# A change to a kernel

A Trainium2 kernel in raw Bass. Each change is traced through the code before it is run; then its result is given, and at the end why.

## The inputs

From the reference program:

~~~python
D_MODEL = 1024
BATCH = 1
SEQ = 1024
DEPTH = 2
CHUNK = 64
N_MEM = 256
Q_BLOCK = 128
RMS_EPS = 1e-6
S5_WIDTH = 512
S5_GROUP = 16
S5_GROUPS = S5_WIDTH // S5_GROUP
S5_STATE = 64
S5_DT_MIN = 1e-3
S5_DT_MAX = 1e-1
MLA_HEADS = 8
MLA_NOPE = 64
MLA_ROPE = 32
MLA_QK = MLA_NOPE + MLA_ROPE
MLA_V = 64
MLA_WIDTH = MLA_HEADS * MLA_V
MLA_Q_LORA = 256
MLA_KV_LORA = 128
ROPE_BASE = 10000.0
M2_INNER = 2 * D_MODEL
M2_HEADDIM = 64
M2_HEADS = M2_INNER // M2_HEADDIM
M2_GROUPS = 4
M2_STATE = 128
M2_CONV = 4
M2_CHUNK = 128
M2_CONV_DIM = M2_INNER + 2 * M2_GROUPS * M2_STATE
M2_DT_MIN = 1e-3
M2_DT_MAX = 1e-1
MEM_HEADS = 4
MEM_HD = 128
MEM_WIDTH = MEM_HEADS * MEM_HD
N_EVEN = (DEPTH + 1) // 2
N_ODD = DEPTH // 2
EVEN_SPLITS = (S5_WIDTH, S5_WIDTH, MLA_Q_LORA, MLA_KV_LORA, MLA_ROPE, MLA_WIDTH, MEM_WIDTH, MEM_WIDTH)
EVEN_IN = sum(EVEN_SPLITS)
EVEN_OUT = S5_WIDTH + MLA_WIDTH + MEM_WIDTH
ODD_SPLITS = (M2_INNER, M2_CONV_DIM, M2_HEADS, MEM_WIDTH, MEM_WIDTH)
~~~

The reference program's inputs, by name, type and shape:

~~~text
x: float32 [1, 1024, 1024]
mem: float32 [1, 256, 1024]
positions: int32 [1, 1024]
norm_g: float32 [2, 1024]
mem_norm_g: float32 [2, 1024]
mem_w_kv: float32 [2, 1024, 1024]
mem_q_norm_g: float32 [2, 128]
mem_k_norm_g: float32 [2, 128]
ev_w_in: float32 [1, 1024, 2976]
ev_w_out: float32 [1, 1536, 1024]
s5_a_re: float32 [1, 32, 64]
s5_a_im: float32 [1, 32, 64]
s5_log_dt: float32 [1, 32]
s5_b_re: float32 [1, 32, 64, 16]
s5_b_im: float32 [1, 32, 64, 16]
s5_c_re: float32 [1, 32, 16, 64]
s5_c_im: float32 [1, 32, 16, 64]
s5_d: float32 [1, 512]
s5_glu_w: float32 [1, 512, 512]
s5_glu_b: float32 [1, 512]
mla_q_a_norm_g: float32 [1, 256]
mla_w_uq: float32 [1, 256, 768]
mla_kv_a_norm_g: float32 [1, 128]
mla_w_ukv: float32 [1, 128, 1024]
mla_q_norm_g: float32 [1, 96]
mla_k_norm_g: float32 [1, 96]
od_w_in: float32 [1, 1024, 6176]
od_w_out: float32 [1, 2560, 1024]
m2_conv_w: float32 [1, 4, 3072]
m2_conv_b: float32 [1, 3072]
m2_dt_bias: float32 [1, 32]
m2_a_log: float32 [1, 32]
m2_d: float32 [1, 32]
m2_norm_g: float32 [1, 2048]
~~~

## The kernel

This version passes the check below. Parts that the changes do not touch are left out, as marked.

~~~python
import math
from contextlib import ExitStack
import concourse.bass as bass
import numpy as np
from concourse import mybir
F32 = mybir.dt.float32
F32R = mybir.dt.float32r
I32 = mybir.dt.int32
ALU = mybir.AluOpType
ACT = mybir.ActivationFunctionType
X = mybir.AxisListType.X
P = 128
D = 1024
S = 1024
TT = S // P
KD = D // P
NM = 256
MT = NM // P
EPS = 1e-6
UC = 256
UE = 2048
SG, SC, SP_, L = 32, 16, 64, 8
NB = S // L
GQ = 8
NQ = SG // GQ
MH, NOPE, ROPE, QK, VD = 8, 64, 32, 96, 64
HR = ROPE // 2
QL, KL_ = 256, 128
HEADS, HD, GRP, NS, CONV = 32, 64, 4, 128, 4
INNER = 2048
HG = HEADS // GRP
GW = INNER // GRP
AH, AD = 4, 128
EV = dict(u=0, za=512, cq=1024, ckv=1280, kr=1408, zb=1440, qm=1952, zm=2464)
OD = dict(z=0, xs=2048, b=4096, c=4608, dt=5120, qm=5152, zm=5664)
NSLOT = 3
TWO_PI = 2 * math.pi
PI_A = 6.28125
PI_B = float(np.float32(np.round((TWO_PI - PI_A) * 2.0**21) / 2.0**21))
PI_C = float(np.float32(TWO_PI - PI_A - PI_B))
MAGIC = 1.5 * 2.0**23
PI_LOW = 3.1415925
SMALL = [
# ... lines 44 to 46 left out
class Plan:
    def __init__(self):
# ... lines 49 to 54 left out
        for layer in range(2):
            self.jobs(("mT", layer), MT)
            for i, name in enumerate(KV_UNITS):
                self.unit((layer, name), 1)
                for t in (2 * i, 2 * i + 1):
                    self.jobs(("xT", layer, t), 1)
            self.jobs(("kT", layer), 1)
            if layer:
                self.unit((1, "dt"), 1)
            for half in range(2):
                self.unit((layer, f"q{half}"), 2)
                if layer and not half:
                    self.jobs(("dtT",), 1)
                self.unit((layer, f"zm{half}"), 2)
                self.jobs(("qss", layer, half), 1)
                self.attention(("mem", layer, half))
                if layer and not half:
                    self.jobs(("cs",), 1)
                self.unit((layer, f"om{half}"), TT)
            if layer == 0:
                self.unit((0, "u0"), 2)
                self.unit((0, "u1"), 2)
                for q in range(NQ):
                    self.jobs(("s5", q), 4)
                    self.unit((0, S5_UNITS[q]), 2)
                    self.jobs(("s5y", q), 1)
                self.unit((0, "zb0"), 2)
                self.jobs(("krT",), 1)
                self.unit((0, "zb1"), 2)
                self.jobs(("glu",), NQ)
                self.jobs(("lss",), 1)
                for half in range(2):
                    self.unit((0, f"oa{half}"), TT)
                for p in range(4):
                    self.jobs(("qkv", p), TT)
                    self.jobs(("qkT", p), 4)
                    self.attention(("mla", p))
                    if p % 2:
                        self.unit((0, f"ob{p // 2}"), TT)
            else:
                self.unit((1, "bc0"), 2)
                for g in range(GRP):
# ... lines 97 to 112 left out
                    for half in range(2):
                        self.jobs(("yT", g, half), TT // 2)
                        self.unit((1, f"oc{g}{half}"), TT)
    def jobs(self, key, count):
        self.base[key] = self.n
        self.n += count
    def unit(self, key, count):
        self.base[key] = self.n
        self.n += count
        self.unit_last[len(self.units)] = self.n - 1
        self.units.append(key)
    def unit_of_jobs(self, key, last):
        self.unit_last[len(self.units)] = last
        self.units.append(key)
    def unit_of_gates(self, key, last):
        self.gate_last[len(self.units)] = last
        self.units.append(key)
    def attention(self, key):
        for step in range(2 * TT + 5):
            for what, i in attention_steps(step):
                if what in ("S", "PT", "TR"):
                    self.att[key + (what, i)] = self.n
                    self.n += 1
KV_UNITS = ("k0", "k1", "v0", "v1")
S5_UNITS = ("za0", "za1", "cq", "ckv")
Z_BEFORE = 4
Z_AFTER = (2, 1, 2, 1, 2, 1, 2, 1)
def z_jobs_after(c):
    n0 = Z_BEFORE + sum(Z_AFTER[:c])
    n1 = n0 + Z_AFTER[c]
    return range(n0 // 2, n1 // 2)
def attention_steps(step):
    out = []
    if step < 2 * TT:
        out.append(("S", step))
    if 0 <= step - 1 < 2 * TT:
        out.append(("PT", step - 1))
    if 0 <= step - 2 < 2 * TT:
        out.append(("PV", step - 2))
    if 0 <= step - 4 < 2 * TT and (step - 4) % 2 == 1:
        out.append(("TR", (step - 4) // 2))
    return out
def build(nc, a, out):
    plan = Plan()
    J = plan.base
    UNIT = {key: n for n, key in enumerate(plan.units)}
    with ExitStack() as ctx:
        arena_base = (nc.sbuf_base + 31) // 32 * 32
        def at(name, offset, shape, dt=F32):
            return nc.alloc_sbuf_tensor_at(name, [P] + list(shape), dt, offset=arena_base + offset)
        KB = 1024
# ... lines 164 to 167 left out
        RAW = at("RAW", 96 * KB, [UE])
        H = at("H", 104 * KB, [TT, D])
        SCR = 136 * KB
        CON = 200 * KB
        def scr(name, kb, shape, dt=F32):
            return at(name, SCR + int(kb * KB), shape, dt)
        small, o = {}, CON
        nsm = sum(n for _, n in SMALL)
        SM = at("SM", CON, [nsm])
# ... lines 177 to 182 left out
        def small_at(name, shape, offset=None):
            nonlocal o
            n = int(np.prod(shape))
            if offset is None:
                offset = (o + 31) // 32 * 32
                o = offset + n * 4
            keep[name] = at(name, offset, shape)
            return keep[name]
# ... lines 191 to 216 left out
        GB = scr("GB", 0, [D])
        XS = [scr(f"XS{i}", 4 + 4 * i, [D]) for i in range(2)]
        JUNK = scr("JUNK", 12, [D])
        MEM = scr("MEM", 16, [MT, D])
        GBM = scr("GBM", 24, [D])
        MTh = scr("MTh", 28, [KD, NM], F32R)
        MTl = scr("MTl", 36, [KD, NM], F32R)
        KM = scr("KM", 44, [MT, AH * AD])
        KSQ = scr("KSQ", 48, [MT, AH * AD])
        VM = scr("VM", 52, [MT, AH * AD])
        KTM = scr("KTM", 56, [AH, NM])
        k_ss = scr("k_ss", 60, [MT * AH])
        k_rs = scr("k_rs", 60.5, [MT * AH])
        QTM = scr("QTM", 0, [2, S])
        QSQ = scr("QSQ", 8, [2, S])
        ZM = scr("ZM", 16, [TT, UC])
        YTMh = scr("YTMh", 24, [2, S], F32R)
        YTMl = scr("YTMl", 32, [2, S], F32R)
        PM = [scr(f"PM{i}", 40 + i, [NM]) for i in range(2)]
        PTM = [scr(f"PTM{i}", 42 + i, [MT, P]) for i in range(2)]
        YM = [scr(f"YM{i}", 44 + i, [2 * AD]) for i in range(2)]
        UT = scr("UT", 0, [NQ, L, NB])
        U = scr("U", 16, [GQ, NB])
        TM = scr("TM", 20, [GQ, P])
        VA = scr("VA", 24, [GQ, P])
        VB = scr("VB", 28, [GQ, P])
        YB = scr("YB", 24, [GQ, NB])
        RR = scr("RR", 28, [GQ, NB])
        EA = scr("EA", 32, [GQ, P])
        EB = scr("EB", 36, [GQ, P])
        CO = scr("CO", 40, [GQ, NB])
        SI = scr("SI", 44, [GQ, NB])
        G = scr("G", 48, [GQ, 2 * L - 1, SC])
        R1 = scr("R1", 48, [GQ, NB])
        R2 = scr("R2", 52, [GQ, NB])
        X1 = scr("X1", 56, [SG, SC])
        X2 = scr("X2", 58, [SG, SC])
        CA = scr("CA", 60, [SG, SC])
        CB = scr("CB", 62, [SG, SC])
        B1 = scr("B1", 16, [SG, SC])
        B2 = scr("B2", 18, [SG, SC])
        s5s = {n: scr(f"s5_{n}", 20 + 0.125 * i, [SG]) for i, n in enumerate(
            ("ar", "ai", "dt", "ard", "ang", "mag", "sin", "cos", "den", "nre", "t1", "t2", "fre", "fim",
             "t3", "t4"))}
        XT4 = scr("XT4", 22, [SG, SC])
        GW_ = scr("GW_", 48, [4, 512])
        ZA = at("ZA", 104 * KB, [NQ, L, NB])
        CQH = at("CQH", 120 * KB, [2, S])
        CKVH = at("CKVH", 128 * KB, [S])
        KRTH = at("KRTH", 132 * KB, [S])
        YIN = at("YIN", 132 * KB, [S])
        YAh = at("YAh", 0, [NQ, S], F32R)
        YAl = at("YAl", 16 * KB, [NQ, S], F32R)
        YP = at("YP", 32 * KB, [NQ, S])
        CQ = scr("CQ", 16, [2, S])
        CKV = scr("CKV", 40, [S])
        KR = scr("KR", 63, [TT, ROPE])
        KRO = small_at("KRO", [TT, ROPE], offset=layer_small)
        WUQ = scr("WUQ", 0, [2, MH * QK])
        WUKV = scr("WUKV", 6, [MH * (NOPE + VD)])
        ZB = scr("ZB", 24, [TT, 512])
        SQL = at("SQL", 48 * KB, [3, S])
        KRS = scr("KRS", 56, [TT, ROPE])
        cosT = scr("cosT", 57, [TT, HR])
        sinT = scr("sinT", 57.5, [TT, HR])
        ANG = scr("ANG", 58, [TT, HR])
        ANG2 = scr("ANG2", 58.5, [TT, HR])
        ANG3 = scr("ANG3", 59, [TT, HR])
        POS = scr("POS", 59.5, [TT], I32)
        POSF = scr("POSF", 59.5 + 0.03125, [TT])
        INV = scr("INV", 59.5625, [HR])
# ... lines 288 to 291 left out
        GQB = scr("GQB", 60.5, [QK])
        GKB = scr("GKB", 61, [QK])
        YL = [scr(f"YL{i}", 62 + 0.5 * i, [P]) for i in range(2)]
        QR = at("QR", 0 * KB, [TT, 2, QK])
        KV = at("KV", 6 * KB, [TT, 2, NOPE + VD])
        SQ = at("SQ", 14 * KB, [TT, 2, QK])
        KF = at("KF", 20 * KB, [TT, 2, QK])
        RT = at("RT", 26 * KB, [TT, 2, HR])
        RT2 = at("RT2", 27 * KB, [TT, 2, HR])
        QT = at("QT", 28 * KB, [2, S])
        KT = at("KT", 36 * KB, [2, S])
        PL = [at(f"PL{i}", (44 + 4 * i) * KB, [S]) for i in range(2)]
        PTL = [at(f"PTL{i}", (52 + 4 * i) * KB, [TT, P]) for i in range(2)]
        QKS = scr("QKS", 61.5, [2, TT * 2])
        KRT = scr("KRT", 44, [S])
# ... lines 307 to 312 left out
        XR = [scr(f"XR{i}", 4.125 * i, [CONV - 1 + S]) for i in range(2)]
        XC = scr("XC", 8.25, [S])
        ZC = scr("ZC", 0, [TT, GW])
        XM = scr("XM", 16, [TT, GW])
        BT = scr("BT", 32, [S])
        CT = scr("CT", 36, [S])
        BM = scr("BM", 40, [TT, P])
        MD = scr("MD", 44, [HG, P])
# ... lines 321 to 323 left out
        XD = scr("XD", 51, [GW])
        XW = scr("XW", 53, [GW])
        HS = scr("HS", 55, [GW])
        T1 = scr("T1", 57, [GW])
        T2 = scr("T2", 59, [GW])
        CBM = scr("CBM", 61, [P])
        ycs = scr("ycs", 61.5, [TT])
        ycr = scr("ycr", 61.625, [TT])
        GNB = scr("GNB", 62, [GW])
        YCh = scr("YCh", 32, [2, S], F32R)
        YCl = scr("YCl", 40, [2, S], F32R)
        DTT = scr("DTT", 60, [S])
        DTA = scr("DTA", 46, [TT, HEADS])
        DTB = scr("DTB", 47, [TT, HEADS])
        DTC = scr("DTC", 51, [TT, HEADS])
        DTD = scr("DTD", 48, [TT, HEADS])
        ABC = scr("ABC", 49, [HEADS])
        DBB = scr("DBB", 49.25, [HEADS])
        PS = ctx.enter_context(nc.psum_tensor("PS", [P, NSLOT + 1, 1024], F32))
        def slot(j):
            return PS[:, j % NSLOT, :]
        def sem(name):
            return ctx.enter_context(nc.semaphore(name))
# ... lines 347 to 380 left out
        g_ready, e_ready, rin_ready = sem("g_ready"), sem("e_ready"), sem("rin_ready")
# ... lines 382 to 400 left out
        def full(j):
            return slot_full[j % NSLOT], j // NSLOT + 1
        def drained(j):
            return slot_free[j % NSLOT], j // NSLOT + 1
        def used(n):
            if n in plan.gate_last:
                m = plan.gate_last[n]
                return z_full[m % 2], m // 2 + 1
            return full(plan.unit_last[n])
        def filled(j):
            return slot_full[j % NSLOT]
        def emptied(j):
            return slot_free[j % NSLOT]
        class Sees:
            def __init__(self):
                self.value = {}
            def __call__(self, s, by=1):
                self.value[s.name] = self.value.get(s.name, 0) + by
                return self.value[s.name]
        pe_sees, act_sees, pool_sees, dve_sees, sp_sees = (Sees() for _ in range(5))
# ... lines 421 to 425 left out
        TRI3 = ((0, 0), (0, 1), (1, 0))
        def plain_mm(pe, o, lhsT, rhs, start=True, stop=True):
            return pe.matmul(o, lhsT, rhs, start=start, stop=stop)
        @block.tensor
        def _(pe):
            def acquire(j):
                if j >= NSLOT:
                    pe.wait_ge(slot_free[j % NSLOT], j // NSLOT)
            def unit_begin(key):
                pe.wait_ge(w_lo, pe_sees(w_lo))
                u = UNIT[key] % 2
                return (Wh[u], Wl[u]), J[key]
            def unit_feature(key, n=UC, xt=(XTh, XTl)):
                w, j = unit_begin(key)
                wv = [x[:, 0:KD * n].rearrange("p (k n) -> p k n", k=KD) for x in w]
                for f in range((n + P - 1) // P):
                    acquire(j + f)
                    for half in range(2):
                        for k in range(KD):
                            for c, (p, q) in enumerate(TRI3):
                                ins = pe.matmul(slot(j + f)[:, half * 512:half * 512 + 512],
                                                wv[p][:, k, f * P:f * P + P],
                                                xt[q][:, k, half * 512:half * 512 + 512],
                                                start=(k == 0 and c == 0), stop=(k == KD - 1 and c == 2))
                    ins.then_inc(filled(j + f), 1)
# ... lines 451 to 479 left out
            def transposes(j, sources):
                acquire(j)
                for i, src in enumerate(sources):
                    n = src.shape[1]
                    ins = pe.transpose(slot(j)[0:n, i * P:i * P + P], src, ident)
                ins.then_inc(filled(j), 1)
            def attention(key, qt, kt, v, p_sb, pt_sb, y_sb, nk, kdim, vd):
                A = att_index[key]
# ... lines 488 to 517 left out
            def narrow_feature(j, w, c0, n, width):
                wv = [x[:, 0:KD * width].rearrange("p (k n) -> p k n", k=KD) for x in w]
                acquire(j)
                for half in range(2):
                    for k in range(KD):
                        for c, (p, q) in enumerate(TRI3):
                            ins = pe.matmul(slot(j)[0:n, half * 512:half * 512 + 512], wv[p][:, k, c0:c0 + n],
                                            (XTh, XTl)[q][:, k, half * 512:half * 512 + 512],
                                            start=(k == 0 and c == 0), stop=(k == KD - 1 and c == 2))
                ins.then_inc(filled(j), 1)
            def narrow_turn(j, src, n):
                acquire(j)
                for t in range(TT):
                    ins = pe.transpose(slot(j)[:, t * n:t * n + n], src[0:n, t * P:t * P + P], ident[0:n, 0:n])
                ins.then_inc(filled(j), 1)
            def mem_part(layer):
# ... lines 534 to 548 left out
                for half in range(2):
# ... lines 550 to 569 left out
                    if layer and not half:
# ... lines 571 to 573 left out
                        dflat = dav[:, :, :].rearrange("p t h -> p (t h)")
                        pe.matmul(slot(j)[:, 0:TT * HEADS], tri, dflat, start=True, stop=True)
                        pe.matmul(slot(j)[:, 512:512 + TT * HEADS], small["ones"].to_broadcast([P, P]), dflat,
                                  start=True, stop=True).then_inc(filled(j), 1)
                    pe.wait_ge(*drained(plan.att["mem", layer, half, "TR", TT - 1]))
                    unit_out((layer, f"om{half}"), [(YTMh[:, f, :], YTMl[:, f, :]) for f in range(2)])
# ... lines 580 to 583 left out
            for q in range(NQ):
                j = J["s5", q]
                pe.wait_ge(g_ready, pe_sees(g_ready))
                acquire(j)
                for g in range(GQ):
                    ins = pe.transpose(slot(j)[:, g * P:g * P + P],
                                       G[:, g, 0:L, :].rearrange("p s c -> p (s c)"), ident)
                ins.then_inc(filled(j), 1)
                acquire(j + 1)
                for g in range(GQ):
                    for t in range(L):
                        ins = pe.matmul(slot(j + 1)[:, g * P + t * SC:g * P + t * SC + SC],
                                        G[:, g, L - 1 - t:2 * L - 1 - t, :].rearrange("p s c -> p (s c)"),
                                        CA[:, GQ * q + g, :], start=True, stop=True)
                ins.then_inc(filled(j + 1), 1)
                pe.wait_ge(*drained(j))
                pe.wait_ge(u_in, pe_sees(u_in, 16 * L))
                for n, v in ((2, VA), (3, VB)):
                    acquire(j + n)
                    for g in range(GQ):
                        ins = pe.matmul(slot(j + n)[:, g * P:g * P + P], v[:, g, :], U[:, g, :],
                                        start=True, stop=True)
                    ins.then_inc(filled(j + n), 1)
                if S5_UNITS[q] == "ckv":
                    w, ju = unit_begin((0, "ckv"))
                    narrow_feature(ju, w, 0, P, P + ROPE)
                    narrow_feature(ju + 1, w, P, ROPE, P + ROPE)
                else:
                    unit_feature((0, S5_UNITS[q]))
                pe.wait_ge(rin_ready, pe_sees(rin_ready))
                pe.wait_ge(*drained(j + 1))
                jy = J["s5y", q]
                acquire(jy)
                for g in range(GQ):
                    o = slot(jy)[:, g * P:g * P + P]
                    pe.matmul(o, TM[:, g, :], U[:, g, :], start=True, stop=False)
                    pe.matmul(o[:, 1:NB], EA[:, g, :], R1[:, g, 0:NB - 1], start=False, stop=False)
                    ins = pe.matmul(o[:, 1:NB], EB[:, g, :], R2[:, g, 0:NB - 1], start=False, stop=True)
                ins.then_inc(filled(jy), 1)
            unit_token((0, "zb0"))
# ... lines 624 to 677 left out
            def x_job(g, f):
                j = J["x", g, f]
                acquire(j)
                for half in range(2):
                    for k in range(KD):
                        for c, (p, q) in enumerate(TRI3):
                            ins = pe.matmul(slot(j)[:, half * 512:half * 512 + 512],
                                            wv[p][:, k, (f % 2) * P:(f % 2) * P + P],
                                            (XTh, XTl)[q][:, k, half * 512:half * 512 + 512],
                                            start=(k == 0 and c == 0), stop=(k == KD - 1 and c == 2))
                ins.then_inc(filled(j), 1)
            def turn(g, i):
                pe.wait_ge(xc_ready, xc_seen(g, i))
                src = BT if i == 0 else XC
                transposes(J["cT", g, i], [src[:, t * P:t * P + P] for t in range(TT)])
            def xc_seen(g, i):
                return 6 * g + (1 if i == 0 else i + 2)
# ... lines 695 to 710 left out
            def decay_sums(g, c):
                j = J["R", g, c]
                acquire(j)
                for i in range(HG):
                    hh = g * HG + i
                    ins = pe.matmul(slot(j)[:, i * P:i * P + P],
                                    dav[:, c, hh:hh + 1].to_broadcast([P, P]), tri, start=True, stop=True)
                ins.then_inc(filled(j), 1)
            def cb(o, c):
                return pe.matmul(o, BT[:, c * P:c * P + P], CT[:, c * P:c * P + P], start=True, stop=True)
            for g in range(GRP):
# ... lines 722 to 744 left out
                for c in range(TT):
# ... lines 746 to 749 left out
                    else:
                        pe.wait_ge(*drained(J["SC", g, c - 1]))
                    pe.matmul(slot(j)[:, 512:1024], CT[:, c * P:c * P + P], HS[:, :], start=True, stop=True)
                    if c < TT - 1:
# ... lines 754 to 782 left out
        def _(act):
            def f(o, i, func, **kw):
                return act.activation(o, i, func, **kw)
            def act_link(ins):
                ins.then_inc(act_step, 1)
                act.wait_ge(act_step, act_sees(act_step))
            def split(n):
                if n >= len(plan.units):
                    return
                act.wait_ge(raw_in, act_sees(raw_in, 32))
                if n >= 2:
                    act.wait_ge(*used(n - 2))
                e = UE if unit_cols(plan.units[n]) is None else KD * unit_cols(plan.units[n])
                f(Wh[n % 2][:, 0:e], RAW[:, 0:e], ACT.Copy).then_inc(w_hi, 1)
            def begin(key):
                split(UNIT[key] + 1)
            def root(x):
                act.wait_ge(mean_ready, act_sees(mean_ready))
                f(x, x, ACT.Sqrt).then_inc(root_ready, 1)
            def hi(j, dst, src):
                act.wait_ge(*full(j))
                f(dst, src, ACT.Copy).then_inc(hi_ready, 1)
            def x_squares(layer):
                for t in range(TT):
                    if layer == 0:
                        act.wait_ge(x_in[t], act_sees(x_in[t], 16))
                    else:
                        act.wait_ge(*drained(J[0, "ob1"] + t))
                    act_link(f(JUNK[:, :], H[:, t, :], ACT.Square, accum_out=ss_x[:, t:t + 1]))
                f(trash[:, 0:1], ss_x[:, 0:1], ACT.Copy).then_inc(squares, 1)
                root(rs_x[:, :])
            def attention(key, p_sb, nk, hi_dst, nf):
# ... lines 815 to 826 left out
            def mem_part(layer):
                act.wait_ge(norm_in, act_sees(norm_in, 48))
                for t in range(MT):
                    act_link(f(JUNK[:, :], MEM[:, t, :], ACT.Square, accum_out=ss_m[:, t:t + 1]))
                f(trash[:, 0:1], ss_m[:, 0:1], ACT.Copy).then_inc(squares, 1)
                root(rs_m[:, 0:MT])
                for t in range(MT):
# ... lines 834 to 849 left out
                if layer:
                    begin((1, "dt"))
                    act.wait_ge(*full(J[1, "dt"]))
                    f(DTT[0:HEADS, :], slot(J[1, "dt"])[0:HEADS, :], ACT.Copy).then_inc(emptied(J[1, "dt"]), 1)
                for half in range(2):
                    key = (layer, f"q{half}")
                    begin(key)
                    for h in range(2):
                        act.wait_ge(*full(J[key] + h))
                        f(QTM[:, h, :], slot(J[key] + h), ACT.Copy).then_inc(emptied(J[key] + h), 1)
                    if layer and not half:
                        act.wait_ge(dtp_in, act_sees(dtp_in, 48))
# ... lines 862 to 882 left out
            def trig(s_arg, c_arg, s, c, sign=1.0):
                act.wait_ge(ang_ready, act_sees(ang_ready))
                f(c, c_arg, ACT.Sin)
                f(s, s_arg, ACT.Sin, scale=sign).then_inc(trig_ready, 1)
# ... lines 887 to 895 left out
            for n in range(2):
                key = (0, f"u{n}")
                begin(key)
                for i in range(2):
                    act.wait_ge(*full(J[key] + i))
                    f(UT[:, 2 * n + i, :, :].rearrange("p s k -> p k s"),
                           slot(J[key] + i).rearrange("p (k s) -> p k s", s=L), ACT.Copy).then_inc(emptied(J[key] + i), 1)
            for q in range(NQ):
                j = J["s5", q]
                act.wait_ge(*full(j))
                if q:
                    act.wait_ge(ym_out, act_sees(ym_out, 16 * L))
                v = slot(j).rearrange("p (g m) -> p g m", g=GQ)
                f(VA[:, :, :], v, ACT.Copy)
                f(VB[:, :, 0:SP_], v[:, :, SP_:P], ACT.Copy)
                f(VB[:, :, SP_:P], v[:, :, 0:SP_], ACT.Copy).then_inc(emptied(j), 1)
                act.wait_ge(*full(j + 1))
                f(TM[:, :, :].rearrange("p g m -> p (g m)"), slot(j + 1), ACT.Copy).then_inc(emptied(j + 1), 1)
                trig(SI[:, :, :], CO[:, :, :], SI[:, :, :], CO[:, :, :], sign=small["sgn"])
                key = (0, S5_UNITS[q])
                begin(key)
                if q == 0:
                    act.wait_ge(h_out, act_sees(h_out, 16 * TT))
                for i in range(2):
                    ju = J[key] + i
                    act.wait_ge(*full(ju))
                    if q < 2:
                        f(ZA[:, 2 * q + i, :, :].rearrange("p s k -> p k s"),
                          slot(ju).rearrange("p (k s) -> p k s", s=L), ACT.Silu).then_inc(emptied(ju), 1)
                    elif q == 2:
                        f(CQH[:, i, :], slot(ju), ACT.Copy).then_inc(emptied(ju), 1)
                    elif i == 0:
                        f(CKVH[:, :], slot(ju), ACT.Copy).then_inc(emptied(ju), 1)
                    if q and i == 0:
                        act.wait_ge(pre_gelu, act_sees(pre_gelu))
                        f(UT[:, q - 1, :, :], UT[:, q - 1, :, :], ACT.Gelu_apprx_tanh).then_inc(gelu_done, 1)
                    if q == 3 and i == 1:
                        f(KRTH[0:ROPE, :], slot(ju)[0:ROPE, :], ACT.Copy).then_inc(emptied(ju), 1)
                jy = J["s5y", q]
                act.wait_ge(*full(jy))
                f(YB[:, :, :].rearrange("p g m -> p (g m)"), slot(jy), ACT.Copy).then_inc(emptied(jy), 1)
            act.wait_ge(*drained(J[0, "ckv"] + 1))
            f(KRT[0:ROPE, :], KRTH[0:ROPE, :], ACT.Copy).then_inc(krt_ready, 1)
            f(CQ[:, :, :], CQH[:, :, :], ACT.Copy)
            f(CKV[:, :], CKVH[:, :], ACT.Copy).then_inc(cq_ready, 1)
            begin((0, "zb0"))
            act.wait_ge(pre_gelu, act_sees(pre_gelu))
# ... lines 943 to 959 left out
            def glu_sigmoid(i):
                j = J["glu",] + i
                act.wait_ge(*full(j))
                f(YP[:, i, :], slot(j), ACT.Sigmoid, bias=small["glub"][:, i:i + 1]).then_inc(emptied(j), 1)
            def glu_hi(i):
                act.wait_ge(glu_sig, act_sees(glu_sig))
                f(YAh[:, i, :].rearrange("p (k s) -> p k s", s=L),
                  YP[:, i, :].rearrange("p (s k) -> p k s", s=L), ACT.Copy).then_inc(ya_hi, 1)
            glu_sigmoid(0)
            for i in range(1, NQ):
# ... lines 970 to 976 left out
            for p in range(4):
# ... lines 978 to 985 left out
                for n in range(2):
                    j = J["qkT", p] + n
                    act.wait_ge(*full(j))
                    f(QT[0:QK, :, 512 * n:512 * n + 512].rearrange("p h (t x) -> p t h x", x=P),
                           slot(j)[0:QK, :].rearrange("p (t h x) -> p t h x", t=4, h=2), ACT.Copy).then_inc(emptied(j), 1)
                attention(("mla", p), PL, lambda t: t + 1,
                          lambda t: YTBh[p % 2][:, t * P:t * P + P].unsqueeze(1), 1)
# ... lines 993 to 995 left out
            def raw(g, n):
                if n in (0, 2, 4):
                    begin((1, f"bc{g}" if n == 0 else f"xs{g}{n // 2 - 1}"))
                j = J[1, f"bc{g}"] + n if n < 2 else J["x", g, n - 2]
                act.wait_ge(*full(j))
                f(XR[n % 2][:, CONV - 1:], slot(j), ACT.Copy).then_inc(emptied(j), 1)
            def z_out(g, m):
                act.wait_ge(z_full[m % 2], (8 * g + m) // 2 + 1)
                half, t = m // 4, 2 * (m % 4)
                f(ZC[:, t:t + 2, half * UC:half * UC + UC],
                  PS[:, NSLOT, (m % 2) * 512:(m % 2) * 512 + 512].rearrange("p (t n) -> p t n", t=2),
                  ACT.Copy).then_inc(z_free[m % 2], 1)
            raw(0, 0)
            raw(0, 1)
            for g in range(GRP):
# ... lines 1011 to 1036 left out
                for t in range(TT):
                    act.wait_ge(gate_ready, act_sees(gate_ready))
                    act_link(f(XD[:, :], XM[:, t, :], ACT.Square, accum_out=ycs[:, t:t + 1]))
                f(trash[:, 0:1], ycs[:, 0:1], ACT.Copy).then_inc(gate_ss, 1)
                root(ycr[:, :])
                if g < GRP - 1:
# ... lines 1043 to 1051 left out
        def _(pool):
            def tt(o, x, y, op=ALU.mult):
                return pool.tensor_tensor(o, x, y, op)
            def split(n):
                pool.wait_ge(w_hi, pool_sees(w_hi))
                e = UE if unit_cols(plan.units[n]) is None else KD * unit_cols(plan.units[n])
                tt(Wl[n % 2][:, 0:e], RAW[:, 0:e], Wh[n % 2][:, 0:e].bitcast(F32), ALU.subtract).then_inc(w_lo, 1)
            done = 0
            def splits(upto):
                nonlocal done
                last = min(UNIT[upto] + 1, len(plan.units) - 1)
                while done <= last:
                    split(done)
                    done += 1
# ... lines 1066 to 1098 left out
            for g in range(GRP):
                splits((1, f"z{g}0"))
                pool.wait_ge(*drained(J["cT", g, 4]))
                for c in range(TT):
                    if c:
                        pool.wait_ge(*drained(J["SC", g, c - 1]))
                    elif g == 0:
                        pool.wait_ge(dt_done, pool_sees(dt_done))
# ... lines 1107 to 1116 left out
        def _(dve):
            def step(ins):
                ins.then_inc(dve_step, 1)
                dve.wait_ge(dve_step, dve_sees(dve_step))
            def tt(o, x, y, op=ALU.mult):
                return dve.tensor_tensor(o, x, y, op)
            def ts(o, x, s1, op0, s2=None, op1=None):
                return dve.tensor_scalar(o, x, s1, s2, op0, op1) if op1 is not None else \
                    dve.tensor_scalar(o, x, s1, None, op0)
            def lo(j, dst, hi_part, src):
                dve.wait_ge(hi_ready, dve_sees(hi_ready))
                tt(dst, src, hi_part.bitcast(F32), ALU.subtract).then_inc(emptied(j), 1)
            def rroot(x, ss, n):
                ts(x, ss, 1.0 / n, ALU.mult, EPS, ALU.add).then_inc(mean_ready, 1)
                dve.wait_ge(root_ready, dve_sees(root_ready))
                step(dve.reciprocal(x, x))
            def normed(src, t, rs, gain, before):
                if before is not None:
                    dve.wait_ge(*full(before))
                dve.scalar_tensor_tensor(XS[t % 2][:, :], src[:, t, :], rs[:, t:t + 1], gain[:, :],
                                         ALU.mult, ALU.mult).then_inc(xs_ready, 1)
            def norm_lo(j, t, dh, dl):
                lo(j, dl[:, :, t * P:t * P + P], dh[:, :, t * P:t * P + P],
                   slot(j).rearrange("p (k n) -> p k n", k=KD))
            def add_h(key):
                for t in range(TT):
                    dve.wait_ge(*full(J[key] + t))
                    tt(H[:, t, :], H[:, t, :], slot(J[key] + t), ALU.add).then_inc(emptied(J[key] + t), 1)
                dve.wait_ge(*drained(J[key] + TT - 1))
            def attention(key, pt_sb, y_sb, z, nk, lo_dst, hi_dst, nf, vd, causal):
                A = att_index[key]
# ... lines 1148 to 1180 left out
            def scales(x, scale):
                step(ts(nsc_q[:, :, :], x, -scale, ALU.mult))
                step(ts(sc_q[:, :, :], x, scale, ALU.mult))
            def step_sizes():
# ... lines 1185 to 1188 left out
                tt(DTA[:, :, :], slot(j)[:, 0:TT * HEADS].rearrange("p (t h) -> p t h", t=TT),
                        DBB[:, :].unsqueeze(1).to_broadcast(allh), ALU.add).then_inc(emptied(j), 1)
                dve.wait_ge(*drained(j))
                dve.scalar_tensor_tensor(DTB[:, :, :], DTA[:, :, :], -1.0, DTA[:, :, :], ALU.mult, ALU.max).then_inc(dt_in, 1)
                dve.wait_ge(dt_exp, dve_sees(dt_exp))
                ts(DTB[:, :, :], DTC[:, :, :], 1.0, ALU.add).then_inc(dt_one, 1)
                dve.wait_ge(dt_ln, dve_sees(dt_ln))
                step(ts(cs[:, :, :], DTB[:, :, :], 1.0, ALU.is_equal))
# ... lines 1197 to 1206 left out
            def decays():
                j = J["cs",]
                dve.wait_ge(*full(j))
                c2 = [v[:, :, :].rearrange("p t h -> p (t h)") for v in (cs, DTA, DTB)]
                step(dve.tensor_copy(c2[0], slot(j)[:, 0:TT * HEADS]))
                dve.tensor_copy(c2[1], slot(j)[:, 512:512 + TT * HEADS]).then_inc(emptied(j), 1)
                dve.wait_ge(*drained(j))
                tt(c2[2], c2[1], c2[0], ALU.subtract).then_inc(cs_ready, 1)
                dve.wait_ge(decay_ready, dve_sees(decay_ready))
                tt(wst[:, :, :], DTC[:, :, :], dtv[:, :, :]).then_inc(dt_done, 1)
            def mem_part(layer):
# ... lines 1218 to 1247 left out
                for half in range(2):
# ... lines 1249 to 1252 left out
                    ts(sc_q[:, :, :].rearrange("p t h -> p (t h)"), slot(j)[:, 0:2 * TT], 1.0 / AD,
                            ALU.mult, EPS, ALU.add).then_inc(emptied(j), 1)
                    dve.wait_ge(root_ready, dve_sees(root_ready))
                    step(dve.reciprocal(sc_q[:, :, :], sc_q[:, :, :]))
# ... lines 1257 to 1264 left out
            def reduce_angle(x, turns, c):
                step(ts(turns, x, 1.0 / TWO_PI, ALU.mult, MAGIC, ALU.add))
                step(ts(turns, turns, MAGIC, ALU.subtract))
                for part in (PI_A, PI_B, PI_C):
                    step(dve.scalar_tensor_tensor(x, turns, -part, x, ALU.mult, ALU.add))
                step(ts(c, x, math.pi / 2, ALU.add))
                step(ts(turns, c, math.pi, ALU.is_gt, -TWO_PI, ALU.mult))
                step(tt(c, c, turns, ALU.add))
                step(ts(c, c, PI_LOW, ALU.min, -PI_LOW, ALU.max))
                step(ts(x, x, PI_LOW, ALU.min, -PI_LOW, ALU.max))
# ... lines 1275 to 1311 left out
            step(tt(z["fim"], z["t1"], z["den"]))
            fre, fim = (z[n].unsqueeze(2).to_broadcast([P, SG, SC]) for n in ("fre", "fim"))
            step(ts(B2[:, :, :], B2[:, :, :], small["nsgn"], ALU.mult))
            step(ts(CA[:, :, :], CA[:, :, :], small["sgn"], ALU.mult))
            step(tt(X1[:, :, :], B1[:, :, :], fre))
            step(tt(XT4[:, :, :], B2[:, :, :], fim))
            step(tt(X1[:, :, :], X1[:, :, :], XT4[:, :, :], ALU.add))
            step(tt(X2[:, :, :], B2[:, :, :], fre))
            step(tt(XT4[:, :, :], B1[:, :, :], fim))
            tt(X2[:, :, :], X2[:, :, :], XT4[:, :, :], ALU.subtract).then_inc(u_ready, 1)
            dve.wait_ge(u_ready, dve_sees(u_ready))
            four = [P, GQ, L, SC]
            def skip_term(q):
                dve.wait_ge(ym_in, dve_sees(ym_in, 16))
                ut = UT[:, q, :, :].rearrange("p s k -> p (s k)")
                dve.scalar_tensor_tensor(ut, ut, small["s5d"][:, q:q + 1], YIN[:, :], ALU.mult, ALU.add
                                         ).then_inc(pre_gelu, 1)
            for q in range(NQ):
                j = J["s5", q]
                if q:
                    dve.wait_ge(*full(J["s5y", q - 1]))
                gs = slice(q * GQ, q * GQ + GQ)
                step(dve.memset(G[:, :, L:, :], 0.0))
                pre, pim = (v[:, L - 1::-1, gs].rearrange("p n g -> p g n").unsqueeze(3).to_broadcast(four)
                            for v in (Pre, Pim))
                x1, x2 = (v[:, gs, :].unsqueeze(2).to_broadcast(four) for v in (X1, X2))
                ea, eb, co = (v[:, :, :].rearrange("p g (t c) -> p g t c", c=SC) for v in (EA, EB, CO))
                step(tt(ea, pim, x2))
                step(tt(G[:, :, 0:L, :], pre, x1))
                tt(G[:, :, 0:L, :], G[:, :, 0:L, :], ea, ALU.add).then_inc(g_ready, 1)
                dve.wait_ge(g_ready, dve_sees(g_ready))
                pre, pim = (v[:, 1:, gs].rearrange("p n g -> p g n").unsqueeze(3).to_broadcast(four)
                            for v in (Pre, Pim))
                ca, cb = (v[:, gs, :].unsqueeze(2).to_broadcast(four) for v in (CA, CB))
                step(tt(ea, pre, ca))
                step(tt(eb, pim, cb))
                step(tt(ea, ea, eb, ALU.subtract))
                step(tt(eb, pre, cb))
                step(tt(co, pim, ca))
                step(tt(eb, eb, co, ALU.add))
                step(ts(EB[:, :, :], EB[:, :, :], small["nsgn"], ALU.mult))
                step(tt(SI[:, :, :], th8[:, gs].unsqueeze(2).to_broadcast([P, GQ, NB]),
                        iota.unsqueeze(1).to_broadcast([P, GQ, NB])))
                dve.wait_ge(*full(j + 1))
                reduce_angle(SI[:, :, :], R1[:, :, :], CO[:, :, :])
                dve.memset(trash[:, 1:2], 0.0).then_inc(ang_ready, 1)
                if q:
                    skip_term(q - 1)
                dve.wait_ge(trig_ready, dve_sees(trig_ready))
                dve.wait_ge(*full(j + 2))
                v = slot(j + 2).rearrange("p (g m) -> p g m", g=GQ)
                tt(R1[:, :, :], CO[:, :, :], v).then_inc(emptied(j + 2), 1)
                dve.wait_ge(*full(j + 3))
                v = slot(j + 3).rearrange("p (g m) -> p g m", g=GQ)
                tt(R2[:, :, :], SI[:, :, :], v).then_inc(emptied(j + 3), 1)
                dve.wait_ge(*drained(j + 3))
                step(tt(R1[:, :, :], R1[:, :, :], R2[:, :, :], ALU.add))
                for g in range(GQ):
                    ins = dve.tensor_tensor_scan(RR[:, g, :], mag8[:, q * GQ + g:q * GQ + g + 1].to_broadcast([P, NB]),
                                                 R1[:, g, :], 0.0, ALU.mult, ALU.add)
                step(ins)
                step(tt(R1[:, :, :], CO[:, :, :], RR[:, :, :]))
                tt(R2[:, :, :], SI[:, :, :], RR[:, :, :]).then_inc(rin_ready, 1)
            def rotate(x1, x2, c, s, t1, t2):
                step(tt(t1, x1, s))
                step(tt(t2, x2, s))
                step(tt(x1, x1, c))
                step(tt(x2, x2, c))
                step(tt(x1, x1, t2, ALU.subtract))
                step(tt(x2, x2, t1, ALU.add))
            skip_term(NQ - 1)
            dve.wait_ge(rope_in, dve_sees(rope_in, 64))
            step(dve.tensor_copy(POSF[:, :], POS[:, :]))
# ... lines 1385 to 1393 left out
            def glu_product(i):
                dve.wait_ge(*drained(J["glu",] + i))
                step(tt(YP[:, i, :], YP[:, i, :], UT[:, i, :, :].rearrange("p s k -> p (s k)")))
                tt(YP[:, i, :], YP[:, i, :], ZA[:, i, :, :].rearrange("p s k -> p (s k)")).then_inc(glu_sig, 1)
            def glu_lo(i):
                dve.wait_ge(ya_hi, dve_sees(ya_hi))
                tt(YAl[:, i, :].rearrange("p (k s) -> p k s", s=L),
                   YP[:, i, :].rearrange("p (s k) -> p k s", s=L),
                   YAh[:, i, :].bitcast(F32).rearrange("p (k s) -> p k s", s=L), ALU.subtract).then_inc(ya_ready, 1)
# ... lines 1403 to 1411 left out
            ts(lss[:, 0, :], slot(j)[:, 0:TT], 1.0 / QL, ALU.mult, EPS, ALU.add)
            ts(lss[:, 1, :], slot(j)[:, TT:2 * TT], 1.0 / KL_, ALU.mult, EPS, ALU.add).then_inc(emptied(j), 1)
            dve.wait_ge(root_ready, dve_sees(root_ready))
            step(dve.reciprocal(rsq[:, :], lss[:, 0, :]))
# ... lines 1416 to 1455 left out
            for g in range(GRP):
                def turned(i):
                    j = J["cT", g, i]
                    dve.wait_ge(*full(j))
                    dst = BM[:, :, :] if i == 0 else XM[:, :, (i - 1) * P:i * P]
                    dve.tensor_copy(dst, slot(j).rearrange("p (t n) -> p t n", t=TT)).then_inc(emptied(j), 1)
# ... lines 1462 to 1482 left out
                def per_head(v, n):
                    return v.unsqueeze(2).to_broadcast([P, HG, n])
                def heads(v):
                    return v.rearrange("p (h n) -> p h n", h=HG)
                def differences(c):
                    j = J["R", g, c]
                    csb = per_head(cs[:, c, hs], P)
                    dve.wait_ge(*full(j))
                    tt(MD[:, :, :], heads(slot(j)), csb, ALU.min).then_inc(emptied(j), 1)
                    dve.wait_ge(*drained(j))
                    tt(MD[:, :, :], MD[:, :, :], csb, ALU.subtract).then_inc(diff_ready, 1)
                def masked(c):
                    dve.wait_ge(seg_ready, dve_sees(seg_ready))
                    tt(MD[:, :, :], MD[:, :, :], CBM[:, :].unsqueeze(1).to_broadcast([P, HG, P])).then_inc(m_ready, 1)
# ... lines 1497 to 1502 left out
                for c in range(TT):
# ... lines 1504 to 1507 left out
                    step(tt(heads(T1[:, :]), heads(slot(j)[:, 512:1024]), per_head(ecs[:, c, hs], HD)))
                    tt(T1[:, :], T1[:, :], slot(j)[:, 0:512], ALU.add).then_inc(emptied(j), 1)
                    dve.wait_ge(*drained(j))
                    dve.wait_ge(t2_ready, dve_sees(t2_ready))
# ... lines 1512 to 1515 left out
                    if c < TT - 1:
                        step(tt(CBM[:, :], slot(j)[:, 512:640], tri))
                    tt(HS[:, :], HS[:, :], slot(j)[:, 0:GW], ALU.add).then_inc(emptied(j), 1)
                    dve.wait_ge(*drained(j))
                    if c < TT - 1:
# ... lines 1521 to 1543 left out
        def _(sp):
# ... lines 1545 to 1558 left out
            def loads(upto):
                nonlocal loaded
                while loaded <= min(upto, len(plan.units) - 1):
                    load(loaded)
                    loaded += 1
            def row(name, i0, n):
                return a[name][i0:i0 + n].rearrange("(o n) -> o n", o=1).to_broadcast([P, n])
            def norm_loads(layer):
                sp.dma_start(GB[:, :], row("norm_g", layer * D, D)).then_inc(norm_in, 16)
                sp.dma_start(MEM[:, :, :], a["mem"].rearrange("(m p) n -> p m n", p=P)).then_inc(norm_in, 16)
                sp.dma_start(GBM[:, :], row("mem_norm_g", layer * D, D)).then_inc(norm_in, 16)
# ... lines 1570 to 1590 left out
            def load_u(q):
                ub = a["u_bounce"][q].rearrange("(g c) (s k) -> s c g k", c=SC, s=L)
                for s in range(L):
                    sp.dma_start(U[s * SC:s * SC + SC, :, :], ub[s]).then_inc(u_in, 16)
            load_u(0)
            for q in range(NQ):
                yb = a["y_bounce"][q].rearrange("(g c) (s k) -> s c g k", c=SC, s=L)
                loads(UNIT[0, S5_UNITS[q]] + 1)
                sp.wait_ge(*drained(J["s5y", q]))
                for s in range(L):
                    sp.dma_start(yb[s], YB[s * SC:s * SC + SC, :, :]).then_inc(ym_out, 16)
                if q < NQ - 1:
                    load_u(q + 1)
# ... lines 1604 to 1644 left out
def unit_cols(key):
    return {"ckv": 160, "dt": HEADS}.get(key[1])
# ... lines 1647 to 1652 left out
    def cols(w, c, m=UC):
        return w[:, c:c + m], KD
    def rows(r):
        return w_out[r + UC * n:r + UC * (n + 1), :], UC // P
# ... lines 1657 to 1684 left out
def kernel(**inputs):
# ... lines 1686 to 1688 left out
    def tiles(x):
        return x.reshape(-1, P).T
    def both(x, y):
        return np.concatenate([x, y], 0)
    rng = np.arange(P, dtype=np.float32)
    sgn = np.where(rng < 64, 1.0, -1.0).astype(np.float32)[:, None]
    small = {
        "ident": np.eye(P, dtype=np.float32), "tri": np.triu(np.ones((P, P), np.float32)),
        "iota": np.tile(np.arange(1, P + 1, dtype=np.float32), (P, 1)), "ones": np.ones((P, 1), np.float32),
# ... lines 1698 to 1723 left out
    aps = {k: nc.dram_tensor("in_" + k, x.shape, mybir.dt.from_np(x.dtype), kind="ExternalInput").ap()
           for k, x in arrays.items()}
    aps["u_bounce"] = nc.dram_tensor("u_bounce", [NQ, P, S], F32, kind="Internal").ap()
    aps["h_bounce"] = nc.dram_tensor("h_bounce", [S, D], F32, kind="Internal").ap()
    aps["y_bounce"] = nc.dram_tensor("y_bounce", [NQ, P, S], F32, kind="Internal").ap()
    out = nc.dram_tensor("out", [S, D], F32, kind="ExternalOutput").ap()
# ... lines 1730 to 1733 left out
~~~

## The check

Each version is built for the chip and then run in the instruction-level simulator with its race detector on. The run must end, and the outputs must be finite and agree with the reference within bounds. A version can fail by a data race, a semaphore race, a deadlock, NaN or inf, wrong values, a read of memory that it has not written, or a refusal by the build. The simulator fills memory that was never written with NaN and refuses most reads of bytes that still belong to an earlier tile.

## Change 1, to the kernel above

~~~diff
--- before.py
+++ after.py
@@ -75,7 +75,7 @@
                 self.unit((0, "u0"), 2)
                 self.unit((0, "u1"), 2)
                 for q in range(NQ):
-                    self.jobs(("s5", q), 4)
+                    self.jobs(("s5", q), 5)
                     self.unit((0, S5_UNITS[q]), 2)
                     self.jobs(("s5y", q), 1)
                 self.unit((0, "zb0"), 2)
@@ -247,6 +247,9 @@
         CO = scr("CO", 40, [GQ, NB])
         SI = scr("SI", 44, [GQ, NB])
         G = scr("G", 48, [GQ, 2 * L - 1, SC])
+        CAF = scr("CAF", 44, [GQ, P])
+        CAD = scr("CAD", 44, [GQ, P + SC])
+        TG = scr("TG", 20, [2 * L - 1, SC])
         R1 = scr("R1", 48, [GQ, NB])
         R2 = scr("R2", 52, [GQ, NB])
         X1 = scr("X1", 56, [SG, SC])
@@ -591,14 +594,14 @@
                 ins.then_inc(filled(j), 1)
                 acquire(j + 1)
                 for g in range(GQ):
-                    for t in range(L):
-                        ins = pe.matmul(slot(j + 1)[:, g * P + t * SC:g * P + t * SC + SC],
-                                        G[:, g, L - 1 - t:2 * L - 1 - t, :].rearrange("p s c -> p (s c)"),
-                                        CA[:, GQ * q + g, :], start=True, stop=True)
+                    ins = pe.matmul(slot(j + 1)[:, 0:(2 * L - 1) * SC], CAF[:, g, :],
+                                    G[:, g, :, :].rearrange("p s c -> p (s c)"), start=(g == 0), stop=(g == GQ - 1))
                 ins.then_inc(filled(j + 1), 1)
+                pe.wait_ge(*drained(j + 1))
+                transposes(j + 2, [TG[:, L - 1 - t:2 * L - 1 - t, :].rearrange("p s c -> p (s c)") for t in range(L)])
                 pe.wait_ge(*drained(j))
                 pe.wait_ge(u_in, pe_sees(u_in, 16 * L))
-                for n, v in ((2, VA), (3, VB)):
+                for n, v in ((3, VA), (4, VB)):
                     acquire(j + n)
                     for g in range(GQ):
                         ins = pe.matmul(slot(j + n)[:, g * P:g * P + P], v[:, g, :], U[:, g, :],
@@ -611,7 +614,7 @@
                 else:
                     unit_feature((0, S5_UNITS[q]))
                 pe.wait_ge(rin_ready, pe_sees(rin_ready))
-                pe.wait_ge(*drained(j + 1))
+                pe.wait_ge(*drained(j + 2))
                 jy = J["s5y", q]
                 acquire(jy)
                 for g in range(GQ):
@@ -910,7 +913,11 @@
                 f(VB[:, :, 0:SP_], v[:, :, SP_:P], ACT.Copy)
                 f(VB[:, :, SP_:P], v[:, :, 0:SP_], ACT.Copy).then_inc(emptied(j), 1)
                 act.wait_ge(*full(j + 1))
-                f(TM[:, :, :].rearrange("p g m -> p (g m)"), slot(j + 1), ACT.Copy).then_inc(emptied(j + 1), 1)
+                f(TG[:, :, :].rearrange("p s c -> p (s c)"), slot(j + 1)[:, 0:(2 * L - 1) * SC], ACT.Copy
+                  ).then_inc(emptied(j + 1), 1)
+                act.wait_ge(*full(j + 2))
+                f(TM[:, :, :].rearrange("p g (t c) -> p t g c", c=SC),
+                  slot(j + 2).rearrange("p (t g c) -> p t g c", t=L, g=GQ), ACT.Copy).then_inc(emptied(j + 2), 1)
                 trig(SI[:, :, :], CO[:, :, :], SI[:, :, :], CO[:, :, :], sign=small["sgn"])
                 key = (0, S5_UNITS[q])
                 begin(key)
@@ -1328,17 +1335,19 @@
                                          ).then_inc(pre_gelu, 1)
             for q in range(NQ):
                 j = J["s5", q]
-                if q:
-                    dve.wait_ge(*full(J["s5y", q - 1]))
                 gs = slice(q * GQ, q * GQ + GQ)
-                step(dve.memset(G[:, :, L:, :], 0.0))
+                step(dve.memset(CAF[:, :, :], 0.0))
+                step(dve.tensor_copy(CAD[:, :, 0:SC], CA[:, gs, :]))
                 pre, pim = (v[:, L - 1::-1, gs].rearrange("p n g -> p g n").unsqueeze(3).to_broadcast(four)
                             for v in (Pre, Pim))
                 x1, x2 = (v[:, gs, :].unsqueeze(2).to_broadcast(four) for v in (X1, X2))
                 ea, eb, co = (v[:, :, :].rearrange("p g (t c) -> p g t c", c=SC) for v in (EA, EB, CO))
-                step(tt(ea, pim, x2))
+                step(tt(co, pim, x2))
+                if q:
+                    dve.wait_ge(*full(J["s5y", q - 1]))
+                step(dve.memset(G[:, :, L:, :], 0.0))
                 step(tt(G[:, :, 0:L, :], pre, x1))
-                tt(G[:, :, 0:L, :], G[:, :, 0:L, :], ea, ALU.add).then_inc(g_ready, 1)
+                tt(G[:, :, 0:L, :], G[:, :, 0:L, :], co, ALU.add).then_inc(g_ready, 1)
                 dve.wait_ge(g_ready, dve_sees(g_ready))
                 pre, pim = (v[:, 1:, gs].rearrange("p n g -> p g n").unsqueeze(3).to_broadcast(four)
                             for v in (Pre, Pim))
@@ -1350,21 +1359,21 @@
                 step(tt(co, pim, ca))
                 step(tt(eb, eb, co, ALU.add))
                 step(ts(EB[:, :, :], EB[:, :, :], small["nsgn"], ALU.mult))
+                dve.wait_ge(*full(j + 1))
                 step(tt(SI[:, :, :], th8[:, gs].unsqueeze(2).to_broadcast([P, GQ, NB]),
                         iota.unsqueeze(1).to_broadcast([P, GQ, NB])))
-                dve.wait_ge(*full(j + 1))
                 reduce_angle(SI[:, :, :], R1[:, :, :], CO[:, :, :])
                 dve.memset(trash[:, 1:2], 0.0).then_inc(ang_ready, 1)
                 if q:
                     skip_term(q - 1)
                 dve.wait_ge(trig_ready, dve_sees(trig_ready))
-                dve.wait_ge(*full(j + 2))
-                v = slot(j + 2).rearrange("p (g m) -> p g m", g=GQ)
-                tt(R1[:, :, :], CO[:, :, :], v).then_inc(emptied(j + 2), 1)
                 dve.wait_ge(*full(j + 3))
                 v = slot(j + 3).rearrange("p (g m) -> p g m", g=GQ)
-                tt(R2[:, :, :], SI[:, :, :], v).then_inc(emptied(j + 3), 1)
-                dve.wait_ge(*drained(j + 3))
+                tt(R1[:, :, :], CO[:, :, :], v).then_inc(emptied(j + 3), 1)
+                dve.wait_ge(*full(j + 4))
+                v = slot(j + 4).rearrange("p (g m) -> p g m", g=GQ)
+                tt(R2[:, :, :], SI[:, :, :], v).then_inc(emptied(j + 4), 1)
+                dve.wait_ge(*drained(j + 4))
                 step(tt(R1[:, :, :], R1[:, :, :], R2[:, :, :], ALU.add))
                 for g in range(GQ):
                     ins = dve.tensor_tensor_scan(RR[:, g, :], mag8[:, q * GQ + g:q * GQ + g + 1].to_broadcast([P, NB]),
~~~

### Trace

1. Hunks in order.
 - Plan: `self.jobs(("s5", q), 5)`, so one more PSUM job per q.
 - Buffers: CAF at SCR 44 KB, [8,128]. CAD at 44 KB, [8,144]. TG at 20 KB, [15,16].
 - PE: job j+1 becomes eight accumulating matmuls of CAF by G. There is a wait on `drained(j + 1)`, then transposes of TG into j+2. The VA and VB products move to j+3 and j+4.
 - PE before s5y: `drained(j + 2)` instead of `drained(j + 1)`.
 - ACT: j+1 goes to TG and j+2 goes to TM.
 - DVE top of loop: memset of CAF, copy into CAD, and the product into `co` now precede the wait on `full(J["s5y", q - 1])`. The G memset follows that wait.
 - DVE later: `full(j + 1)` moves above the SI product, and the R1 and R2 sources become j+3 and j+4.

2. Job numbers. Per q: s5 takes j..j+4, the unit takes j+5 and j+6, s5y takes j+7. The PE acquires in exactly that order. Slot reuse:
 - j+3 waits for j, drained by ACT through the VB copy.
 - j+4 waits for j+1, drained by the TG copy.
 - j+5 waits for j+2, drained by the TM copy.
 - j+6 waits for j+3, drained by DVE through R1.
 - j+7 waits for j+4, drained by DVE through R2.
 Each job has one fill and one drain increment. All indices go through `j % NSLOT` and `j // NSLOT`, so the four extra jobs in total only shift residues.

3. Is the CAF/CAD diagonal right? CAD[g, 0:16] starts at float 144g = 128g + 16g, which is CAF[g, 16g:16g+16]. The first is float 0. For g=3 it is 432 = 3·128+48. For g=7 it is 1008..1023, the last sixteen floats of CAF's 1024. CAD's nominal extent reaches 48.5 KB into G, but the access stays below 48 KB.

4. Is the product the same? Output row (g,c), column (s',c') is the sum over k of CA[k,g,c]·G[k,g,s',c']. The other g contribute zero times G, which is written in full (0:L and L:). The transpose of `TG[:, L - 1 - t:2 * L - 1 - t, :]` puts TG[(g c), 7-t+s, c'] at partition (s c'), column t·128+(g c). For t=0 the rows are 7..14, for t=3 they are 4..11, for t=7 they are 0..7; all lie within 15. ACT reads the slot as `(t g c)` and writes TM viewed as `p t g c`. That equals the old TM.

5. Legality. The matmul output is 240 fp32 columns, 960 bytes, one bank. `start=(g == 0)` opens one group and nothing else opens a group in that bank meanwhile. Operands are fp32 SBUF with 128 partitions. The transposes write 1024 columns, 128 at a time, each within one bank. ACT reads PSUM and writes SBUF.

6. TG lies in TM's first 960 bytes. Does the TG write meet a PE read of old TM? At the end of q-1 ACT executes `act.wait_ge(*full(jy))`, after s5y has read TM. Does the TM write meet the TG reads? ACT waits `full(j + 2)`, incremented by the last transpose; PE matmuls complete in program order. TG is visible to the PE through `pe.wait_ge(*drained(j + 1))`, on the TG copy's own increment. At q=0 the old s5s and XT4 values at 20..24 KB are finished before g_ready.

7. G, EA and EB at the next q. The G memset writes bytes of R1 and R2, which s5y reads on the PE; it still follows `full(J["s5y", q - 1])`. EA and EB are written after that wait too, and the first product now goes to CO rather than EA. CO at 40..44 KB was last read by `step(tt(R1[:, :, :], CO[:, :, :], RR[:, :, :]))`, which is waited on.

8. CAF and SI share 44..48 KB. Forward direction within one q: the PE reads CAF in j+1; SI is written after the moved `dve.wait_ge(*full(j + 1))`. R1 inside `reduce_angle` overwrites G after the same wait. Both close.

9. Backward direction, q-1 to q: which access of SI is last? The loop ends with `tt(R2[:, :, :], SI[:, :, :], RR[:, :, :]).then_inc(rin_ready, 1)`, which reads all 4 KB of SI. It is not wrapped in `step`, and DVE never waits on rin_ready; only the PE does. The next DVE instruction at q=1 is `step(dve.memset(CAF[:, :, :], 0.0))`, writing the same 4 KB. The wait inside `step` comes after the memset, so it does not order the earlier read.

10. Did the old code order this pair? There, `dve.wait_ge(*full(J["s5y", q - 1]))` stood first. It follows the PE's rin_ready wait and hence the completion of the SI read. The change moved that wait below the memset, the CAD copy and the CO product. The ordering went with it.

11. Does DVE program order suffice? The Trainium skill, VectorE: DVE Perf Modes, describes the DRAIN between ops as a start-to-start gap and not a data-visibility fence, and measures stale reads for read-after-write. For a write after a read it states no guarantee; on silicon the read would probably finish first.

12. The printed code shows how the detector is treated. `tt(G..., ALU.add).then_inc(g_ready, 1)` is followed by `dve.wait_ge(g_ready, dve_sees(g_ready))`. In the old code the next DVE write was `ea`, which that instruction had just read, while G itself was not read next by DVE. So that wait protected a DVE write after a DVE read. ACT likewise links successive squares that share only the JUNK output through `act_link`. Same-engine conflicts are therefore waited for even when they are not read-after-write. At q=1, 2 and 3 the pair SI read / CAF write has no such wait.

13. At q=0: bytes 44..48 KB held KM and YM, consumed by the PE and drained in the memory part, partly left out. No printed line leaves a read pending.

14. Deadlock. The PE waits `drained(j + 1)`; ACT needs full(j), for q>0 ym_out, then full(j+1). ym_out needs SP after `drained(J["s5y", q-1])`, already past. DVE's earlier `full(j + 1)` needs g_ready, already issued. ACT's trig needs ang_ready, set before DVE waits for trig_ready. No cycle appears.

15. Weighing. Values, slots and PSUM use hold. The one open place is the CAF memset at q=1 over SI, which the preceding unwaited R2 product still reads. It occurs on every schedule if the detector does not count queue order on DVE as order, and would be reported before any output is compared. If queue order does count for a write after a read, the version passes. The forecast is a data race, with a real chance of a pass.

Verdict before the run: it fails with a data race (chance of passing: 34 in 100).

### Result

The version read memory that it had not written, or went out of bounds.

~~~text
RuntimeError: Attempt to read data for sbuf tensor CAF_115 (id: 72) accessed memory that's potentially conflicting with
  - CAD_116 (line 162, 
~~~

## Trying a fix

The message refuses a read through `CAF_115` because its bytes conflict with `CAD_116`. Line 162, the return in `at` that allocates every such tensor, belongs to the `CAD_116` entry; the message is cut there. DVE zeroes the 4 KB through `CAF`, then `tensor_copy(CAD[:, :, 0:SC], CA[:, gs, :])` writes eight pieces at floats 144g. The PE's `CAF[:, g, :]` includes piece g. Step 3's arithmetic holds, but those bytes now belong to another tensor. The `CAD` copy set this off. The diagonal must be written under CAF's own name, at `CAF[:, g, g * SC:g * SC + SC]`. Step 9's separate gap remains: at q=1 the CAF memset follows an unwaited read of SI. Waiting on `rin_ready` closes it and keeps the early work before `full(J["s5y", q - 1])`.

~~~diff
--- before.py
+++ after.py
@@ -249,5 +249,4 @@
         G = scr("G", 48, [GQ, 2 * L - 1, SC])
         CAF = scr("CAF", 44, [GQ, P])
-        CAD = scr("CAD", 44, [GQ, P + SC])
         TG = scr("TG", 20, [2 * L - 1, SC])
         R1 = scr("R1", 48, [GQ, NB])
@@ -1338,5 +1337,7 @@
                 gs = slice(q * GQ, q * GQ + GQ)
                 step(dve.memset(CAF[:, :, :], 0.0))
-                step(dve.tensor_copy(CAD[:, :, 0:SC], CA[:, gs, :]))
+                for g in range(GQ):
+                    ins = dve.tensor_copy(CAF[:, g, g * SC:g * SC + SC], CA[:, q * GQ + g, :])
+                step(ins)
                 pre, pim = (v[:, L - 1::-1, gs].rearrange("p n g -> p g n").unsqueeze(3).to_broadcast(four)
                             for v in (Pre, Pim))
@@ -1382,4 +1383,5 @@
                 step(tt(R1[:, :, :], CO[:, :, :], RR[:, :, :]))
                 tt(R2[:, :, :], SI[:, :, :], RR[:, :, :]).then_inc(rin_ready, 1)
+                dve.wait_ge(rin_ready, dve_sees(rin_ready))
             def rotate(x1, x2, c, s, t1, t2):
                 step(tt(t1, x1, s))
~~~

Memset and diagonal now both write through CAF, so the matmul reads only its own tensor. The eight copies are disjoint and the last one is waited on, as with the scans. The new wait puts the SI read before the next CAF memset; DVE itself has issued that increment, so no cycle arises. Remaining risks are another use of `rin_ready` in left-out lines and a later fault hidden behind the first read, such as TG over TM. A pass is likely. Chance of passing: 84 in 100.

The patched version passed the check.

The pass bears out the refusal's cause. The first two hunks change the name under which the diagonal is written and split its one copy into eight: the bytes and addresses are the same, so they satisfy the check's rule and alter no value. For the reported read they therefore only quiet the check. The `rin_ready` wait adds real order, but no run had these two hunks without it, so its need is unproven. It keeps DVE's next work from starting before the R2 product ends. The patched version was not run on a chip.

## Why change 1 failed

The check's printed rule decides: most reads, this matmul's among them, are refused when their bytes still belong to another tensor, whatever the address arithmetic gives. Before the change no diagonal was built at 44 KB: the PE read its factor straight from `CA[:, GQ * q + g, :]`, and SI was written in full under its own name before each use. A chip has only the addresses, which were the intended ones, with `step` and `g_ready` waited for.

The trace in hindsight. Step 3 stopped short. "CAD[g, 0:16] starts at float 144g = 128g + 16g, which is CAF[g, 16g:16g+16]" is right arithmetic, but it treats equal addresses as enough. It never asked under which name those bytes were last written, although the check as printed refuses most reads of bytes that still belong to an earlier tile. The two `scr` lines, the CAD copy and the PE operand `CAF[:, g, :]` showed it. Step 15's "The one open place" therefore missed this one.

Steps 9 to 12 and 15 chose a later place, the SI read against the CAF memset at q = 1. The refusal already follows at q = 0, so the failing run says nothing about that pair. Step 10 is right that the moved wait had covered it. Whether the detector would have flagged the gap was not run, so step 12's inference about same-engine conflicts and the "every schedule" of step 15 stay unproven.

To carry over. When a change lays two named SBUF tensors over the same bytes, check that every read uses the name that last wrote those bytes; for most reads equal addresses do not satisfy this checker, while views of one tensor do.
